# FFN second stage: pacing of the last two activation-block preparations, the spill of block NK-2 and the late second sums

A Trainium2 kernel in Tile, reviewed for correctness before it was run.

## The reference

~~~python
import math
import jax, jax.numpy as jnp
from jax import lax
import numpy as np
D_MODEL = 1024
BATCH = 1
SEQ = 512
DEPTH = 1
BRANCH_WIDTH = D_MODEL
N_BRANCH = 3
EPS = 1e-6
NEG_INF = -1e30
FORCED = 1e4
LRU_WIDTH = BRANCH_WIDTH
LRU_BLOCKS = 8
LRU_BLOCK = LRU_WIDTH // LRU_BLOCKS
CONV_WIDTH = 4
LRU_C = 8.0
NSA_HEADS = 16
NSA_KV_HEADS = 4
NSA_GROUP = NSA_HEADS // NSA_KV_HEADS
NSA_HEAD_DIM = BRANCH_WIDTH // NSA_HEADS
NSA_WIDTH = NSA_HEADS * NSA_HEAD_DIM
CMP_BLOCK = 32
CMP_STRIDE = 16
CMP_HIDDEN = 256
SLC_BLOCK = 64
SLC_TOP_N = 8
SLC_Q_BLOCK = 64
WINDOW = 256
Q_BLOCK = 128
GLA_HEADS = 4
GLA_KEY_WIDTH = D_MODEL // 2
GLA_VALUE_WIDTH = BRANCH_WIDTH
GLA_DK = GLA_KEY_WIDTH // GLA_HEADS
GLA_DV = GLA_VALUE_WIDTH // GLA_HEADS
GLA_GATE_RANK = 16
GLA_TAU = 16.0
GLA_CHUNK = 32
REL_BUCKETS = 32
REL_MAX_EXACT = 16
REL_MAX_DIST = 128
D_FF = -(-8 * D_MODEL // (3 * 256)) * 256
IN_SIZES = (
    LRU_WIDTH,
    LRU_WIDTH,
    NSA_WIDTH,
    6 * NSA_KV_HEADS * NSA_HEAD_DIM,
    3 * NSA_HEADS,
    GLA_KEY_WIDTH,
    GLA_KEY_WIDTH,
    GLA_VALUE_WIDTH,
    GLA_VALUE_WIDTH,
    GLA_GATE_RANK,
    N_BRANCH * D_MODEL,
)
IN_WIDTH = sum(IN_SIZES)
kernel_name = "hybrid_rglru_nsa_gla_block"
def rms_norm(x, g):
    xf = x.astype(jnp.float32)
    y = xf * lax.rsqrt(jnp.mean(xf * xf, axis=-1, keepdims=True) + EPS)
    return (y * g.astype(jnp.float32)).astype(x.dtype)
def rel_bucket(dist):
    n = jnp.maximum(dist, 0)
    nf = jnp.maximum(n, REL_MAX_EXACT).astype(jnp.float32)
    large = REL_MAX_EXACT + (jnp.log(nf / REL_MAX_EXACT) / math.log(REL_MAX_DIST / REL_MAX_EXACT)
                             * (REL_BUCKETS - REL_MAX_EXACT)).astype(jnp.int32)
    large = jnp.minimum(large, REL_BUCKETS - 1)
    return jnp.where(n < REL_MAX_EXACT, n, large)
def rglru_mixer(xa, ga, conv_w, conv_b, w_gates, b_gates, lam):
    B_, S_, _ = xa.shape
    f32 = jnp.float32
    xc = lax.conv_general_dilated(
        xa, conv_w[:, None, :].astype(xa.dtype), window_strides=(1,),
        padding=[(CONV_WIDTH - 1, 0)], dimension_numbers=("NWC", "WIO", "NWC"),
        feature_group_count=LRU_WIDTH) + conv_b
    xb = xc.reshape(B_, S_, LRU_BLOCKS, LRU_BLOCK)
    gates = jnp.einsum("bsnc,knce->kbsne", xb, w_gates).reshape(2, B_, S_, LRU_WIDTH) + b_gates[:, None, None, :]
    r = jax.nn.sigmoid(gates[0].astype(f32))
    i = jax.nn.sigmoid(gates[1].astype(f32))
    log_a = -LRU_C * r * jax.nn.softplus(-lam.astype(f32))
    a = jnp.exp(log_a)
    u = jnp.sqrt(-jnp.expm1(2.0 * log_a)) * (i * xc.astype(f32))
    def combine(left, right):
        a1, b1 = left
        a2, b2 = right
        return a1 * a2, a2 * b1 + b2
    _, h = lax.associative_scan(combine, (a, u), axis=1)
    return h.astype(xa.dtype) * jax.nn.gelu(ga)
def compress_blocks(t, pos_emb, w1, w2):
    B_, G_, S_, hd = t.shape
    r = CMP_BLOCK // CMP_STRIDE
    n_cmp = S_ // CMP_STRIDE - r + 1
    ch = t.reshape(B_, G_, S_ // CMP_STRIDE, CMP_STRIDE, hd)
    blocks = jnp.concatenate([ch[:, :, j:j + n_cmp] for j in range(r)], axis=3) + pos_emb
    return jax.nn.gelu(blocks.reshape(B_, G_, n_cmp, CMP_BLOCK * hd) @ w1) @ w2
def nsa_mixer(q, kv, gate, rel_table, cmp_pos, cmp_w1, cmp_w2):
    B_, S_, _ = q.shape
    G, R, hd = NSA_KV_HEADS, NSA_GROUP, NSA_HEAD_DIM
    f32 = jnp.float32
    q = q.reshape(B_, S_, G, R, hd).transpose(0, 2, 3, 1, 4) * (hd ** -0.5)
    kv = kv.reshape(B_, S_, 6, G, hd).transpose(2, 0, 3, 1, 4)
    k_cmp, v_cmp, k_slc, v_slc, k_win, v_win = kv[0], kv[1], kv[2], kv[3], kv[4], kv[5]
    tbl = rel_table.reshape(REL_BUCKETS, G, R)
    pos = jnp.arange(S_)
    kc = compress_blocks(k_cmp, cmp_pos[0], cmp_w1[0], cmp_w2[0])
    vc = compress_blocks(v_cmp, cmp_pos[1], cmp_w1[1], cmp_w2[1])
    n_cmp = kc.shape[2]
    cmp_end = jnp.arange(n_cmp) * CMP_STRIDE + CMP_BLOCK - 1
    valid_c = cmp_end[None, :] <= pos[:, None]
    bias_c = tbl[rel_bucket(pos[:, None] - cmp_end[None, :])].transpose(2, 3, 0, 1)
    logit_c = jnp.einsum("bgrsd,bgcd->bgrsc", q, kc).astype(f32) + bias_c
    p_c = jax.nn.softmax(jnp.where(valid_c, logit_c, NEG_INF), axis=-1) * valid_c
    o_cmp = jnp.einsum("bgrsc,bgcd->bgrsd", p_c.astype(q.dtype), vc)
    n_slc = S_ // SLC_BLOCK
    top_n = min(SLC_TOP_N, n_slc)
    slc_start = jnp.arange(n_slc) * SLC_BLOCK
    cmp_start = cmp_end - (CMP_BLOCK - 1)
    overlap = jnp.clip(jnp.minimum(cmp_start[:, None] + CMP_BLOCK, slc_start[None, :] + SLC_BLOCK)
                       - jnp.maximum(cmp_start[:, None], slc_start[None, :]), 0).astype(f32) / CMP_BLOCK
    imp = jnp.einsum("bgrsc,cj->bgsj", p_c, overlap)
    blk = jnp.arange(n_slc)[None, :]
    cur = (pos // SLC_BLOCK)[:, None]
    forced = (blk == 0) | (blk == cur) | (blk == cur - 1)
    score = jnp.where(forced, FORCED, jnp.where(blk <= cur, imp, -FORCED))
    _, sel = lax.top_k(score, top_n)
    kb = k_slc.reshape(B_, G, n_slc, SLC_BLOCK, hd)
    vb = v_slc.reshape(B_, G, n_slc, SLC_BLOCK, hd)
    nqs = S_ // SLC_Q_BLOCK
    q_blk = q.reshape(B_, G, R, nqs, SLC_Q_BLOCK, hd).transpose(3, 0, 1, 2, 4, 5)
    sel_blk = sel.reshape(B_, G, nqs, SLC_Q_BLOCK, top_n).transpose(2, 0, 1, 3, 4)
    bi = jnp.arange(B_)[:, None, None, None]
    gi = jnp.arange(G)[None, :, None, None]
    gi5 = jnp.arange(G)[None, :, None, None, None]
    tbl_g = tbl.transpose(1, 0, 2)
    def slc_block(args):
        qb, sb, start = args
        ks = kb[bi, gi, sb]
        vs = vb[bi, gi, sb]
        tq = start + jnp.arange(SLC_Q_BLOCK)
        tk = sb[..., None] * SLC_BLOCK + jnp.arange(SLC_BLOCK)
        dist = tq[:, None, None] - tk
        bias = tbl_g[gi5, rel_bucket(dist)].transpose(0, 1, 5, 2, 3, 4)
        logit = jnp.einsum("bgrqd,bgqnld->bgrqnl", qb, ks).astype(f32) + bias
        logit = jnp.where((dist >= 0)[:, :, None], logit, NEG_INF)
        p = jax.nn.softmax(logit.reshape(B_, G, R, SLC_Q_BLOCK, top_n * SLC_BLOCK), axis=-1)
        p = p.reshape(B_, G, R, SLC_Q_BLOCK, top_n, SLC_BLOCK)
        return jnp.einsum("bgrqnl,bgqnld->bgrqd", p.astype(qb.dtype), vs)
    o_slc = lax.map(slc_block, (q_blk, sel_blk, jnp.arange(nqs) * SLC_Q_BLOCK))
    o_slc = o_slc.transpose(1, 2, 3, 0, 4, 5).reshape(B_, G, R, S_, hd)
    nqb = S_ // Q_BLOCK
    nband = WINDOW // Q_BLOCK + 1
    def band(t):
        tp = jnp.pad(t, ((0, 0), (0, 0), ((nband - 1) * Q_BLOCK, 0), (0, 0)))
        tb = tp.reshape(B_, G, nqb + nband - 1, Q_BLOCK, hd)
        return jnp.concatenate([tb[:, :, j:j + nqb] for j in range(nband)], axis=3)
    kw, vw = band(k_win), band(v_win)
    qi = jnp.arange(Q_BLOCK)
    kj = jnp.arange(nband * Q_BLOCK)
    dist_w = (nband - 1) * Q_BLOCK + qi[:, None] - kj[None, :]
    key_pos = jnp.arange(nqb)[:, None] * Q_BLOCK - (nband - 1) * Q_BLOCK + kj[None, :]
    mask_w = ((dist_w >= 0) & (dist_w < WINDOW))[None] & (key_pos >= 0)[:, None, :]
    bias_w = tbl[rel_bucket(dist_w)].transpose(2, 3, 0, 1)[:, :, None]
    qw = q.reshape(B_, G, R, nqb, Q_BLOCK, hd)
    logit_w = jnp.einsum("bgrnqd,bgnkd->bgrnqk", qw, kw).astype(f32) + bias_w
    p_w = jax.nn.softmax(jnp.where(mask_w, logit_w, NEG_INF), axis=-1)
    o_win = jnp.einsum("bgrnqk,bgnkd->bgrnqd", p_w.astype(q.dtype), vw).reshape(B_, G, R, S_, hd)
    g = jax.nn.sigmoid(gate).reshape(B_, S_, 3, G, R).transpose(2, 0, 3, 4, 1)[..., None]
    o = g[0] * o_cmp + g[1] * o_slc + g[2] * o_win
    return o.transpose(0, 3, 1, 2, 4).reshape(B_, S_, NSA_WIDTH)
def gla_mixer(q, k, v, og, lr, wa2, ba, norm_g):
    B_, S_, _ = q.shape
    f32 = jnp.float32
    nc = S_ // GLA_CHUNK
    log_alpha = jax.nn.log_sigmoid((lr @ wa2 + ba).astype(f32)) / GLA_TAU
    def heads(t, d):
        return t.reshape(B_, nc, GLA_CHUNK, GLA_HEADS, d).transpose(1, 0, 3, 2, 4).astype(f32)
    qh = heads(q, GLA_DK) * (GLA_DK ** -0.5)
    kh = heads(k, GLA_DK)
    vh = heads(v, GLA_DV)
    b = jnp.cumsum(heads(log_alpha, GLA_DK), axis=3)
    q_t = qh * jnp.exp(b)
    k_t = kh * jnp.exp(-b)
    b_last = b[:, :, :, -1:]
    k_end = kh * jnp.exp(b_last - b)
    decay = jnp.exp(b_last[:, :, :, 0])
    causal = jnp.tril(jnp.ones((GLA_CHUNK, GLA_CHUNK), bool))
    att = jnp.where(causal, jnp.einsum("nbhcd,nbhsd->nbhcs", q_t, k_t), 0.0)
    o_intra = jnp.einsum("nbhcs,nbhse->nbhce", att, vh)
    def step(state, xs):
        q_c, ke_c, v_c, dec_c = xs
        o = jnp.einsum("bhcd,bhde->bhce", q_c, state)
        state = state * dec_c[..., None] + jnp.einsum("bhcd,bhce->bhde", ke_c, v_c)
        return state, o
    s0 = jnp.zeros((B_, GLA_HEADS, GLA_DK, GLA_DV), f32)
    _, o_inter = lax.scan(step, s0, (q_t, k_end, vh, decay))
    o = rms_norm(o_intra + o_inter, norm_g)
    o = o.transpose(1, 0, 3, 2, 4).reshape(B_, S_, GLA_VALUE_WIDTH)
    return o.astype(og.dtype) * jax.nn.silu(og)
def hybrid_layer(x, rel_table, norm_g, w_in, conv_w, conv_b, lru_w_gates, lru_b_gates, lru_lambda,
                 cmp_pos, cmp_w1, cmp_w2, gla_wa2, gla_ba, gla_norm, w_branch, w_out, w_ffn_in, w_ffn_out):
    B_, S_, D_ = x.shape
    h = rms_norm(x, norm_g[0])
    proj = h @ w_in
    cuts, acc = [], 0
    for size in IN_SIZES[:-1]:
        acc += size
        cuts.append(acc)
    (lru_x, lru_g, nsa_q, nsa_kv, nsa_gate, gla_q, gla_k, gla_v, gla_og, gla_lr,
     merge_logit) = jnp.split(proj, cuts, axis=-1)
    y_a = rglru_mixer(lru_x, lru_g, conv_w, conv_b, lru_w_gates, lru_b_gates, lru_lambda)
    y_b = nsa_mixer(nsa_q, nsa_kv, nsa_gate, rel_table, cmp_pos, cmp_w1, cmp_w2)
    y_c = gla_mixer(gla_q, gla_k, gla_v, gla_og, gla_lr, gla_wa2, gla_ba, gla_norm)
    gates = jax.nn.sigmoid(merge_logit.reshape(B_, S_, N_BRANCH, D_))
    merged = (gates[:, :, 0] * (y_a @ w_branch[0])
              + gates[:, :, 1] * (y_b @ w_branch[1])
              + gates[:, :, 2] * (y_c @ w_branch[2]))
    x = x + rms_norm(merged @ w_out, norm_g[1])
    h = rms_norm(x, norm_g[2])
    gt, up = jnp.split(h @ w_ffn_in, 2, axis=-1)
    x = x + rms_norm((jax.nn.silu(gt) * up) @ w_ffn_out, norm_g[3])
    return x
def setup_inputs(seed: int = 0) -> dict:
    key = jax.random.key(seed)
    ks = jax.random.split(key, 20)
    f32 = jnp.float32
    def nrm(k, shape, scale):
        return jax.random.normal(k, shape, f32) * scale
    u = jax.random.uniform(ks[8], (DEPTH, LRU_WIDTH), f32, 0.9, 0.999)
    s = u ** (1.0 / LRU_C)
    return {
        "x": nrm(ks[0], (BATCH, SEQ, D_MODEL), 1.0),
        "rel_table": nrm(ks[1], (REL_BUCKETS, NSA_HEADS), 0.5),
        "norm_g": 1.0 + nrm(ks[2], (DEPTH, 4, D_MODEL), 0.05),
        "w_in": nrm(ks[3], (DEPTH, D_MODEL, IN_WIDTH), D_MODEL ** -0.5),
        "conv_w": nrm(ks[4], (DEPTH, CONV_WIDTH, LRU_WIDTH), CONV_WIDTH ** -0.5),
        "conv_b": nrm(ks[5], (DEPTH, LRU_WIDTH), 0.01),
        "lru_w_gates": nrm(ks[6], (DEPTH, 2, LRU_BLOCKS, LRU_BLOCK, LRU_BLOCK), LRU_BLOCK ** -0.5),
        "lru_b_gates": nrm(ks[7], (DEPTH, 2, LRU_WIDTH), 0.01),
        "lru_lambda": jnp.log(s) - jnp.log1p(-s),
        "cmp_pos": nrm(ks[9], (DEPTH, 2, CMP_BLOCK, NSA_HEAD_DIM), 0.1),
        "cmp_w1": nrm(ks[10], (DEPTH, 2, CMP_BLOCK * NSA_HEAD_DIM, CMP_HIDDEN), (CMP_BLOCK * NSA_HEAD_DIM) ** -0.5),
        "cmp_w2": nrm(ks[11], (DEPTH, 2, CMP_HIDDEN, NSA_HEAD_DIM), CMP_HIDDEN ** -0.5),
        "gla_wa2": nrm(ks[12], (DEPTH, GLA_GATE_RANK, GLA_KEY_WIDTH), GLA_GATE_RANK ** -0.5),
        "gla_ba": 1.0 + nrm(ks[13], (DEPTH, GLA_KEY_WIDTH), 0.5),
        "gla_norm": 1.0 + nrm(ks[14], (DEPTH, GLA_DV), 0.05),
        "w_branch": nrm(ks[15], (DEPTH, N_BRANCH, BRANCH_WIDTH, D_MODEL), BRANCH_WIDTH ** -0.5),
        "w_out": nrm(ks[16], (DEPTH, D_MODEL, D_MODEL), D_MODEL ** -0.5),
        "w_ffn_in": nrm(ks[17], (DEPTH, D_MODEL, 2 * D_FF), D_MODEL ** -0.5),
        "w_ffn_out": nrm(ks[18], (DEPTH, D_FF, D_MODEL), D_FF ** -0.5),
    }
def reference(x, rel_table, norm_g, w_in, conv_w, conv_b, lru_w_gates, lru_b_gates, lru_lambda,
              cmp_pos, cmp_w1, cmp_w2, gla_wa2, gla_ba, gla_norm, w_branch, w_out, w_ffn_in, w_ffn_out):
    for l in range(DEPTH):
        x = hybrid_layer(x, rel_table, norm_g[l], w_in[l], conv_w[l], conv_b[l], lru_w_gates[l],
                         lru_b_gates[l], lru_lambda[l], cmp_pos[l], cmp_w1[l], cmp_w2[l],
                         gla_wa2[l], gla_ba[l], gla_norm[l], w_branch[l], w_out[l],
                         w_ffn_in[l], w_ffn_out[l])
    return x
_drawn_inputs = setup_inputs
def setup_inputs(seed=0):
    import zlib
    import numpy as np
    out = dict(_drawn_inputs(seed))
    spreads = {}
    factors = {'lru_b_gates': 31.647}
    for name, (base, spread) in spreads.items():
        noise = np.random.default_rng([zlib.crc32(name.encode()), seed]).standard_normal(out[name].shape)
        drawn = base * np.exp(spread * noise) if base else spread * noise
        out[name] = __import__('jax').numpy.asarray(drawn.astype(out[name].dtype))
    for name, factor in factors.items():
        out[name] = (out[name] * factor).astype(out[name].dtype)
    return out
~~~

## The kernel before

This version passed the check below.

Parts that the change does not touch are left out, as marked.

~~~python
import math
from contextlib import ExitStack
import numpy as np
import concourse.bass as bass
import concourse.tile as tile
from concourse import mybir
from concourse._compat import with_exitstack
F32 = mybir.dt.float32
F32R = mybir.dt.float32r
I32 = mybir.dt.int32
AF = mybir.ActivationFunctionType
OP = mybir.AluOpType
AX = mybir.AxisListType
PSUM = bass.MemoryType.PSUM
DRAM = bass.MemoryType.DRAM
S, D, DFF = 512, 1024, 2816
TB = S // 128
EPS = 1e-6
NEG = -1e30
G, R, HD = 4, 4, 64
NCMP = 31
CH = 32
GELU_C = math.sqrt(2.0 / math.pi)
LRU_X, LRU_G, NSA_Q, NSA_KV = 0, 1024, 2048, 3072
NSA_GATE, GLA_Q, GLA_K, GLA_V, GLA_OG, GLA_LR, MERGE = 4608, 4656, 5168, 5680, 6704, 7728, 7744
INW = 10816
K_CMP, V_CMP, K_SLC, V_SLC, K_WIN, V_WIN = (NSA_KV + 256 * i for i in range(6))
JMAX = 511
LINE = 640
WARM, WARM2 = 16, 6
ZC = (2, 3)
QORD = (0, 3, 1, 2)
NQ, NP1, NP2, NPSB, NBIAS = 4, 3, 3, 5, 4
WMAX = 383
WLINE = 512
# ... lines 36 to 48 left out
def hybrid_block_kernel(ctx, tc, x, rel_table, norm_g, w_in, conv_w, conv_b, lru_w_gates, lru_b_gates,
# ... lines 50 to 57 left out
    consts = ctx.enter_context(tc.tile_pool(name="consts", bufs=1))
    wpool = ctx.enter_context(tc.tile_pool(name="wpool", bufs=3))
    dram = ctx.enter_context(tc.tile_pool(name="dram", bufs=1, space=DRAM))
    state = {"lo": 0}
    def load_raw(aps, tag="wraw"):
        raw = wpool.tile([128, 1024], F32, name="wraw")
# ... lines 64 to 66 left out
    def split_w(raw, lo_eng):
        hi = wpool.tile([128, 1024], F32R, name="whi")
        lo = wpool.tile([128, 1024], F32R, name="wlo")
# ... lines 70 to 95 left out
    def psum_t(pools=None):
        return [p.tile([128, S], F32, name="gps", tag=t) for p, t in (pools or gpools)]
    def psum_tok():
        ps = [p.tile([128, 2, 256], F32, name="gps", tag=t) for p, t in gpools]
# ... lines 100 to 138 left out
    ident = consts.tile([128, 128], F32)
    ii = consts.tile([128, 64], F32)
    blkmask = consts.tile([128, 4], F32)
    validc = consts.tile([128, 1], F32)
    cst = consts.tile([128, 4], F32)
    g0 = consts.tile([128, 8], F32)
    par = consts.tile([128, 128], F32)
# ... lines 146 to 149 left out
    hp = ctx.enter_context(tc.tile_pool(name="hp", bufs=1))
    hh = hp.tile([128, 8, S], F32R, name="hh")
    hl = hp.tile([128, 8, S], F32R, name="hl")
    hT = (hh, hl)
    def rstd_of(ss, n, pool):
        w = ss.shape[1]
        m = pool.tile([128, w], F32, name="rs_m", bufs=2)
        r = pool.tile([128, w], F32, name="rs_r", bufs=2)
        t = pool.tile([128, w], F32, name="rs_t", bufs=2)
# ... lines 159 to 169 left out
    def transpose_split(src, tb, dst, pool, tag):
        dh, dl = dst
        for q4 in range(2):
            ps = pool.tile([128, 4, 128], F32, name="tps", tag=tag)
# ... lines 174 to 181 left out
    pg = psum_ctx.enter_context(tc.tile_pool(name="pg", bufs=1, space=PSUM))
    pa = psum_ctx.enter_context(tc.tile_pool(name="pa", bufs=4, space=PSUM))
    pt = psum_ctx.enter_context(tc.tile_pool(name="pt", bufs=2, space=PSUM))
    po = psum_ctx.enter_context(tc.tile_pool(name="po", bufs=1, space=PSUM))
    gpools = [(pg, "g"), (po, "o")]
    smallT = consts.tile([128, S], F32R)
    gates = consts.tile([128, TB, 48], F32)
    yfc = tc.tile_pool(name="yf", bufs=1, side="right")
    yf = yfc.__enter__()
    mo = tc.tile_pool(name="mo", bufs=1, side="right")
    mo_pool = mo.__enter__()
    line_d = dram.tile([16, LINE + WLINE], F32, name="line_d")
    NK = DFF // 256
    rows_d = dram.tile([DFF // 2, D], F32, name="rows_d")
    cols_d = dram.tile([DFF, D // 2], F32, name="cols_d")
    x1_d = dram.tile([128, TB, D], F32, name="x1_d")
    t_d = [dram.tile([512, DFF], F32, name=f"t{i}_d") for i in range(1, 5)]
    raw2_d = dram.tile([128, NK - 1, 3, 256], F32, name="raw2_d")
    M = mo_pool.tile([128, 8, S], F32, name="M")
    with tc.tile_pool(name="pre", bufs=1) as pp:
        xts = [pp.tile([128, D], F32, name=f"xt{tb}") for tb in range(TB)]
# ... lines 203 to 209 left out
        g8 = pp.tile([8, 128], F32, name="g8")
        a_.dma_start(g8, dap(norm_g, 0, [[128, 8], [1, 128]]))
        wz = pp.tile([128, 128], F32, name="wz")
        v_.memset(wz, 0.0)
        a_.activation(cst[:, 2:3], cst[:, 0:1], AF.Sqrt)
        gp8 = po.tile([128, 128], F32, name="gp8", tag="o")
# ... lines 216 to 219 left out
        tps = [[p.tile([128, 2, 256], F32, name="tps", tag=t) for p, t in banks] for banks in
               (((pa, "a"), (pa, "a"), (pa, "a"), (pa, "a")), ((pt, "pt"), (pt, "pt"), (pa, "a"), (pa, "a")))]
        ck = []
        def ck_cast(kh):
            hi = wpool.tile([128, 1024], F32R, name="whi")
            lo = wpool.tile([128, 1024], F32R, name="wlo")
# ... lines 226 to 231 left out
        with tc.manual_schedule(engines={mybir.EngineType.PE, mybir.EngineType.DVE, mybir.EngineType.Activation}):
            ps0 = psum_t()
            ms, rs_ = [], []
            def square(tb):
                ss = pp.tile([128, 1], F32, name=f"ss{tb}")
                jk = pp.tile([128, D], F32, name="jk")
                a_.activation(jk, xts[tb], AF.Square, accum_out=ss)
                m = pp.tile([128, 1], F32, name=f"m{tb}")
                v_.tensor_scalar(m, ss, 1.0 / D, EPS, op0=OP.mult, op1=OP.add)
                ms.append(m)
            def root(tb):
                r = pp.tile([128, 1], F32, name=f"r{tb}")
                a_.activation(r, ms[tb], AF.Sqrt)
                rs_.append(r)
            def scale(tb):
                xt, m, r = xts[tb], ms[tb], rs_[tb]
                t = pp.tile([128, 1], F32, name=f"t{tb}")
# ... lines 249 to 314 left out
    def small_consts(pp):
        v_.tensor_tensor(ii, ident[:, 0:64], ident[:, 64:128], op=OP.add)
        b32 = pp.tile([128, 4], F32, name="b32")
        b32b = pp.tile([128, 4], F32, name="b32b")
# ... lines 319 to 322 left out
        pi = pp.tile([128, 1], F32, name="pi")
        g_.iota(pi, pattern=[[0, 1]], base=96, channel_multiplier=-1, allow_small_or_imprecise_dtypes=True)
        v_.tensor_scalar(validc, pi, 0.0, None, op0=OP.is_ge)
    def small_inputs(pp):
        ws = pp.tile([128, 8, 64], F32, name="ws", tag="psb", bufs=NPSB)
        sy.dma_start(ws[:, :, 0:16], dap(w_in, GLA_LR, [[INW, 128], [128 * INW, 8], [1, 16]]))
        sy.dma_start(ws[:, :, 16:64], dap(w_in, NSA_GATE, [[INW, 128], [128 * INW, 8], [1, 48]]))
        pr = pp.tile([128, 128], F32, name="pr", tag="psb", bufs=NPSB)
# ... lines 331 to 337 left out
        tb33 = pp.tile([33, 16], F32, name="tb33")
# ... lines 339 to 341 left out
        for c0, n in ((0, LINE), (LINE, WLINE)):
            t = pp.tile([33, n], F32, name="selt", tag="bias", bufs=NBIAS)
# ... lines 344 to 346 left out
    def small_params(pp, ws, pr, tb33, selt):
        pps = pt.tile([128, 128], F32, name="pps", tag="pt")
        pe.transpose(pps, pr, ident)
        v_.tensor_copy(par, pps)
        for (c0, n), t in zip(((0, LINE), (LINE, WLINE)), selt):
            line = pp.tile([16, n], F32, name="line", tag="bias", bufs=NBIAS)
            for c in range(0, n, 512):
                m = min(512, n - c)
                lps = pt.tile([128, 512], F32, name="lps", tag="pt")
# ... lines 356 to 358 left out
    def small_proj(pp, ws):
        w2 = pp.tile([128, 8, 128], F32R, name="ws2", tag="p1", bufs=NP1)
        v_.tensor_copy(w2[:, :, 0:64], ws)
        v_.tensor_tensor(w2[:, :, 64:128], ws, f(w2[:, :, 0:64]), op=OP.subtract)
        sps = pa.tile([128, S], F32, name="sps", tag="a")
# ... lines 364 to 366 left out
        gps = pt.tile([128, TB, 64], F32, name="gtps", tag="pt")
        srev = pp.tile([128, TB, 128], F32, name="srev", tag="psb", bufs=NPSB)
# ... lines 369 to 372 left out
        lr = pp.tile([16, S], F32, name="lr", tag="t_o", bufs=2)
# ... lines 374 to 380 left out
    yb = yf.tile([128, 2, R, S], F32, name="yf")
# ... lines 382 to 386 left out
    ap_ = actx.enter_context(tc.tile_pool(name="att", bufs=1))
    KW = 2 * S + 64
    KH = [ap_.tile([128, KW], F32R, name=f"kh{i}") for i in range(2)]
    KL = [ap_.tile([128, KW], F32R, name=f"kl{i}") for i in range(2)]
    VV = [ap_.tile([128, TB, 256], F32, name=f"vv{i}") for i in range(2)]
    VC = ap_.tile([128, G, HD], F32, name="vc")
    PC = [ap_.tile([128, 128], F32, name=f"pc{i}") for i in range(TB)]
# ... lines 394 to 400 left out
    def cmp_blocks(kind, x2):
        pos = par[:, 68 + 16 * kind:84 + 16 * kind]
        xp = []
        for jh in range(2):
            t = ap_.tile([128, 8, G, 32], F32, name="xp", tag="p1", bufs=NP1)
# ... lines 406 to 420 left out
    def cmp_mlp(kind, hid):
        ge = ap_.tile([128, 2, 128], F32, name="ge", tag="t_o", bufs=2)
        for hb in range(2):
            sq = ap_.tile([128, 128], F32, name="gsq", tag="psb", bufs=NPSB)
# ... lines 425 to 430 left out
    def cmp_out(kind, ge):
        w2t = ap_.tile([128, 2, 128], F32, name="w2t")
# ... lines 433 to 435 left out
        if kind == 0:
            ps = pa.tile([128, 128], F32, name="kcps", tag="a")
# ... lines 438 to 447 left out
        else:
            ps = pa.tile([128, HD], F32, name="vcps", tag="a")
# ... lines 450 to 462 left out
    def feed(jobs):
# ... lines 464 to 481 left out
        for i, (segs, evac, tok) in enumerate(jobs):
            two = pcs[2 * i:2 * i + 2]
            for n in range(2):
                ps = pg.tile([128, S], F32, name="gps", tag="g")
# ... lines 486 to 511 left out
    def q_job(gp, r2):
        def evac(ps, n):
            q = qs_[gp, 2 * r2 + n] = ap_.tile([128, 2, S], F32R, name="q", bufs=NQ)
# ... lines 515 to 523 left out
    def do(jb):
        segs, evac, tok = jb
        ch = chunk(w_in, 0, INW, segs)
        if tok:
            ps = [p.tile([128, 2, 256], F32, name="gps", tag=t) for p, t in gpools]
# ... lines 529 to 536 left out
    def load_bias(gp, r):
        for gi in range(2):
            b = ap_.tile([128, S + 384], F32, name="bias", bufs=NBIAS)
# ... lines 540 to 546 left out
    HALF = [slice(gi * 64, gi * 64 + 64) for gi in range(2)]
    def att_scores(gp, r, qb):
# ... lines 549 to 557 left out
        p1 = ap_.tile([128, 2, S], F32, name="p1", bufs=NP1)
        p2 = ap_.tile([128, 2, 384], F32, name="p2", bufs=NP2)
        pc = PC[qb]
        mx = ap_.tile([128, 3, 2], F32, name="mx", bufs=3)
        sm = ap_.tile([128, 3, 2], F32, name="sm", bufs=3)
        sc = ap_.tile([128, 3, 2], F32, name="sc", bufs=3)
        s1, s2 = [[pa.tile([128, S], F32, name=nm, tag="a") for _ in range(2)] for nm in ("s1", "s2")]
# ... lines 565 to 592 left out
    def att_turn(gp, r, qb, probs, out):
# ... lines 594 to 596 left out
        for u in range(0, len(blocks), 2):
            tps = pt.tile([128, 2, 2, 128], F32, name="ptp", tag="pt")
            psb = ap_.tile([128, 2, 2, 128], F32, name="psb", bufs=NPSB)
# ... lines 600 to 615 left out
    def att_out(gp, r, qb, blocks):
        first, last = qb == QORD[0], qb == QORD[-1]
        if first:
            opss[0] = po.tile([128, S], F32, name="ops", tag="o")
# ... lines 620 to 632 left out
    x2 = [ap_.tile([128, G, S // 2], F32, name="x2", tag="q", bufs=NQ) for _ in range(2)]
# ... lines 634 to 638 left out
    hids = [[pa.tile([128, 128], F32, name="hid", tag="a") for _ in range(2)]]
# ... lines 640 to 652 left out
    hids.append([pa.tile([128, 128], F32, name="hid", tag="a") for _ in range(2)])
# ... lines 654 to 665 left out
    probs, turned = {}, {}
    steps = [8] + [4] * len(its) + [8]
    with tc.manual_schedule(engines={mybir.EngineType.PE, mybir.EngineType.DVE, mybir.EngineType.Activation,
                                     mybir.EngineType.SP}):
        for i in range(len(its) + 2):
# ... lines 671 to 678 left out
            if 0 < i <= len(its):
                turned[i - 1] = []
                turn = att_turn(*its[i - 1], probs.pop(i - 1), turned[i - 1])
            first = steps[i] // 2
            for _ in range(first):
                next(work, None)
            for j in range(steps[i] - first):
                next(turn, None)
                if j == 0 and i < len(its):
# ... lines 688 to 695 left out
    class Banks:
        def __init__(self, *pools):
            self.pools, self.i = pools, -1
        def tile(self, shape, dt, name, tag):
            self.i += 1
            p, t = self.pools[self.i % len(self.pools)]
            return p.tile(shape, dt, name=name, tag=t)
    pg, pa = Banks((pa, "a")), Banks((pg, "g"), (po, "o"))
    gpools = [(pg, "g"), (pg, "g")]
    yp = mctx.enter_context(tc.tile_pool(name="yp", bufs=1))
    mp = mctx.enter_context(tc.tile_pool(name="mp", bufs=1))
# ... lines 707 to 710 left out
    def new_y(src):
        Y[:] = [yp.tile([128, 8, S], F32R, name="yh"), yp.tile([128, 8, S], F32R, name="yl"), src]
    Y, L, Z = [], {}, {}
# ... lines 714 to 763 left out
    tick = mp.tile([128, 1], F32, name="tick")
# ... lines 765 to 793 left out
    def stream_vog(act, *after):
        ps = [pg.tile([128, S], F32, name="gps", tag="g") for _ in range(TB)]
# ... lines 796 to 815 left out
    ya = mp.tile([128, 8, S], F32, name="ya")
    wr = mp.tile([16, 512], F32, name="wr", tag="sg", bufs=2)
    wa = mp.tile([128, 512], F32R, name="wa", tag="sg", bufs=2)
    BB = [mp.tile([128, S], F32, name=f"bb{h}") for h in range(4)]
    lctx = ExitStack()
    lp = lctx.enter_context(tc.tile_pool(name="lru", bufs=1))
    new_y(yb.rearrange("p g r t -> p (g r) t"))
    def log1p_small(e, pool, w):
        u = pool.tile([128, w], F32, name="lp_u")
        l = pool.tile([128, w], F32, name="lp_l")
        m = pool.tile([128, w], F32, name="lp_m")
# ... lines 827 to 837 left out
    sp8 = lp.tile([128, 8], F32, name="sp8")
    sn8 = lp.tile([128, 8], F32, name="sn8")
    e8 = lp.tile([128, 8], F32, name="e8")
    sy.dma_start(wr, gla_wa2[0])
    def lru_params():
# ... lines 843 to 846 left out
        cmask = Z["mask"] = mp.tile([128, S], F32, name="cmask", tag="sg", bufs=2)
# ... lines 848 to 856 left out
    def gate_weights(cp):
        raw = lp.tile([128, 2, 2, 128], F32, name="gwr")
# ... lines 859 to 861 left out
        gwh = lp.tile([128, 2, 2, 128], F32R, name="gwh")
        gwl = lp.tile([128, 2, 2, 128], F32R, name="gwl")
# ... lines 864 to 866 left out
    def conv(cp, pss, then=None):
        xh = lp.tile([128, 2, S], F32R, name="xh")
        xl = lp.tile([128, 2, S], F32R, name="xl")
        xc = lp.tile([128, 2, S], F32, name="xc")
# ... lines 871 to 885 left out
    def gelu_in(pss):
        th = L["th"] = lp.tile([128, 2, S], F32, name="th")
        g2 = L["g2"] = lp.tile([128, 2, S], F32, name="g2")
        ga = L["ga"] = lp.tile([128, 2, S], F32, name="ga")
# ... lines 890 to 893 left out
    def gate_products(cp):
        rr = L["rr"] = lp.tile([128, 2, S], F32, name="rr")
        ii_ = L["ii"] = lp.tile([128, 2, S], F32, name="ii_")
        gwh, gwl = L["gw"]
        for j in range(2):
            for kk, o in ((0, rr), (1, ii_)):
                ct = 2 * cp + j
                ps = pt.tile([128, S], F32, name="rips", tag="pt") if kk else pa.tile([128, S], F32, name="rips", tag="a")
# ... lines 902 to 912 left out
    def lru_exp(cp):
        a2 = L["a2"] = lp.tile([128, 2, S], F32, name="a2")
# ... lines 915 to 926 left out
    def z_products():
        t = yf.tile([128, 8, S], F32, name="yf")
        Z["e"] = [t[:, h] for h in range(4)]
        for h in range(4):
            ps = pa.tile([128, S], F32, name="zps", tag="a") if h < 2 else pt.tile([128, S], F32, name="zps", tag="pt")
# ... lines 932 to 969 left out
    gp_ = gctx.enter_context(tc.tile_pool(name="gla", bufs=1))
    def gla_exp(h):
        B = BB[h]
        Bc = B.rearrange("p (n c) -> p n c", c=CH)
        eb, en, ee = [gp_.tile([128, S], F32, name=n) for n in ("eb", "en", "ee")]
# ... lines 975 to 980 left out
    def gla_qk(psq, psk, eb, KT, KE):
        d = eb.rearrange("p (b n c) -> p b n c", b=4, c=CH)[:, :, :, 31]
        QT = gp_.tile([128, 4, 7, CH], F32, name="qt")
        QS = gp_.tile([128, 4, 4, CH], F32, name="qs", bufs=2)
# ... lines 985 to 989 left out
        sfx = gp_.tile([128, 4, 5], F32, name="sfx")
# ... lines 991 to 996 left out
        KS = gp_.tile([128, 3, 4, CH], F32, name="ks")
# ... lines 998 to 1003 left out
    def gla_scores(at, QT, KS, KT, KE):
        atf = at.rearrange("p b n c -> p b (n c)")
        ps = pa.tile([128, 4, 128], F32, name="atps", tag="a")
# ... lines 1007 to 1010 left out
        tps = pt.tile([128, 3, 128], F32, name="kstp", tag="pt")
        for b2 in range(2):
            ps = pa.tile([128, 2, 6, CH], F32, name="itps", tag="a")
# ... lines 1014 to 1024 left out
        KST = gp_.tile([128, 3, 128], F32, name="kst")
        v_.tensor_copy(KST, tps)
        return KST
    def gla_state(KST, V, sfx):
        ST = gp_.tile([128, 3, 256], F32, name="st")
        kv = [pa.tile([128, 2, 256], F32, name="kvps", tag="a") for _ in range(2)]
# ... lines 1031 to 1037 left out
    def gla_out(at, QS, ST, V):
        atf = at.rearrange("p b n c -> p b (n c)")
        O = gp_.tile([128, TB, 256], F32, name="go")
        ss = gp_.tile([128, TB], F32, name="gss")
        jk = gp_.tile([128, 256], F32, name="gjk")
        for b2 in range(2):
            po_ = pt.tile([128, 2, 256], F32, name="ops2", tag="pt")
# ... lines 1045 to 1053 left out
    def gla_gate(O, ss, sg):
        rs = rstd_of(ss, 256, gp_)
        yt = gp_.tile([128, TB, 256], F32, name="gyt")
# ... lines 1057 to 1059 left out
    def gla_turn(h, yt):
        for j in range(2):
            tp = pt.tile([128, S], F32, name="ytp", tag="pt")
# ... lines 1063 to 1065 left out
    gnb = gp_.tile([128, 256], F32, name="gnb")
    sy.dma_start(gnb, dap(gla_norm, 0, [[0, 128], [1, 256]]))
    cb = gp_.tile([128, 4, 32], F32, name="cb")
    AT = [gp_.tile([128, 4, 4, 32], F32, name=f"at{i}") for i in range(2)]
# ... lines 1070 to 1077 left out
    yc = yf.tile([128, 8, S], F32, name="yf")
    G_ = {}
# ... lines 1080 to 1085 left out
    for h in range(4):
# ... lines 1087 to 1098 left out
        V = gp_.tile([128, TB, 256], F32, name="gv")
        sg = gp_.tile([128, TB, 256], F32, name="gsg")
# ... lines 1101 to 1104 left out
        KST = gla_scores(AT[h % 2], QT, KS, *e_[1:])
# ... lines 1106 to 1108 left out
    def merge_stream(i, last):
        for c in range(4):
# ... lines 1111 to 1117 left out
            sgs = [mp.tile([128, S], F32, name="sg", bufs=2) for _ in range(2)]
# ... lines 1119 to 1129 left out
            if first:
                gla_turn(3, yt)
                gctx.close()
                mtp = mtc.enter_context(tc.tile_pool(name="mtp", bufs=1, side="right"))
                mT.extend(mtp.tile([128, 8, S], F32R, name=n) for n in ("mth", "mtl"))
# ... lines 1135 to 1138 left out
    x1 = yf.tile([128, TB, D], F32, name="yf")
    octx = ExitStack()
    wop = octx.enter_context(tc.tile_pool(name="wop", bufs=1))
    xp_ = octx.enter_context(tc.tile_pool(name="mix", bufs=1))
    gb1 = xp_.tile([128, D], F32, name="gb1")
    gb2 = xp_.tile([128, D], F32, name="gb2")
# ... lines 1145 to 1147 left out
    def wo_piece(i):
# ... lines 1149 to 1153 left out
        else:
            hi = wop.tile([128, 1024], F32R, name=f"woh{i}")
            lo = wop.tile([128, 1024], F32R, name=f"wol{i}")
# ... lines 1157 to 1165 left out
    def wo_psum():
        return [pg.tile([128, 512], F32, name="gps", tag="g") for _ in range(2)]
    def norm_half(tb, hf, ps):
        if hf == 0:
            mixes[tb] = xp_.tile([128, D], F32, name="mix", bufs=3)
            ssms[tb] = xp_.tile([128, 2], F32, name="ssm", bufs=3)
        jk = xp_.tile([128, 512], F32, name="mjk", bufs=1)
        a_.activation(jk, ps, AF.Square, accum_out=ssms[tb][:, hf:hf + 1])
        v_.tensor_tensor(mixes[tb][:, hf * 512:hf * 512 + 512], ps, gb1[:, hf * 512:hf * 512 + 512], op=OP.mult)
    def norm_in(tbs, pss):
        ss = xp_.tile([128, len(tbs)], F32, name="ss1", bufs=2)
# ... lines 1177 to 1181 left out
    def norm_x(tbs, ss):
        rs = rstd_of(ss, D, xp_)
        ss = xp_.tile([128, len(tbs)], F32, name="ss2", bufs=2)
        for i, tb in enumerate(tbs):
            v_.scalar_tensor_tensor(x1[:, tb], mixes[tb], rs[:, i:i + 1], x1[:, tb], op0=OP.mult, op1=OP.add)
            jk = xp_.tile([128, D], F32, name="mjk2", bufs=1)
# ... lines 1188 to 1210 left out
    h2 = [hp.tile([128, 8, S], F32R, name=n) for n in ("hh", "hl")]
# ... lines 1212 to 1228 left out
    kept = mo_pool.tile([128, 4, 1024], F32R, name="fw", tag="M", bufs=1)
# ... lines 1230 to 1250 left out
            norm_out((2,), s2)
        if i in (3, 6):
            fw.append(ffn_piece(js[1], i // 4))
        if i == 4:
            norm_half(3, 0, ps[0])
    pss = [wo_psum() for _ in range(2)]
    s3 = norm_in((3,), ps[1:])
    part(pss[0], fw[0], 0, t0, True, False)
    turn(2)
    s3 = norm_x((3,), s3)
    norm_out((3,), s3)
    part(pss[0], fw[1], 1, t0, False, False)
    part(pss[1], fw[2], 0, t0, True, False)
    part(pss[1], fw[3], 1, t0, False, False)
    fw.append(ffn_piece(js[2], 0))
    turn(3)
    pss.append([pa.tile([128, 512], F32, name="gps", tag="a") for _ in range(2)])
    part(pss[2], fw[4], 0, t0, True, False)
    for tb in range(TB):
        sy.dma_start(x1_d[:, tb], x1[:, tb])
    octx.close()
    mtc.close()
    fp = ctx.enter_context(tc.tile_pool(name="ffn", bufs=1))
    fictx = ExitStack()
    fi = fictx.enter_context(tc.tile_pool(name="ffi", bufs=1, side="right"))
    LS1, LS2 = {}, {}
    NLS = 6
    fixed = {}
    def ls_tile(k):
        if k < NLS:
            return fp.tile([128, 2, 4, 256], F32R, name="ls", bufs=NLS)
        if k % 2 == 0:
            p, t = ((mo_pool, "M"), (yf, "yf"))[k // 2 - NLS // 2]
            fixed[k // 2] = p.tile([128, 2, 2, 4, 256], F32R, name="lsf", tag=t)
        return fixed[k // 2][:, k % 2]
    def am_tile():
        return fp.tile([128, 7, 256], F32, name="am", bufs=2)
    def first_sums(t):
        A = t[:, 3:7]
        v_.tensor_tensor(t[:, 0:2], A[:, 0:2], A[:, 3:4].to_broadcast([128, 2, 256]), op=OP.subtract)
        v_.tensor_tensor(t[:, 2], A[:, 2], A[:, 0], op=OP.subtract)
    def second_sums(t):
        A = t[:, 3:7]
        v_.tensor_tensor(t[:, 0:2], A[:, 1:3], A[:, 0:4:3], op=OP.subtract)
        a_.copy(t[:, 2], A[:, 3])
    def split_hi(t, src, n):
        a_.copy(t[:, 0, :n], src)
    def split_lo(t, src, n):
        v_.tensor_tensor(t[:, 1, :n], src, f(t[:, 0, :n]), op=OP.subtract)
    ams, sgs, ys = {}, {}, {}
    def ffn_gate(q, ps):
        sg = sgs[q] = fp.tile([128, S], F32, name="fsg", bufs=2)
        a_.activation(sg, ps, AF.Silu)
    def am_of(q):
        k, u = divmod(q, 2)
        if u == 0:
            ams[k] = am_tile()
        return ams[k][:, 3 + 2 * u:5 + 2 * u].rearrange("p a t -> p (a t)")
    def ffn_mul(q, pu):
        v_.tensor_tensor(am_of(q), sgs.pop(q), pu, op=OP.mult)
    def prep(k):
        t = ams[k]
        def out_():
            second_sums(t)
        def hi():
            LS1[k] = ls_tile(k) if k < NK - 1 else HP[0][:, 0]
            split_hi(LS1[k], t[:, 0:4], 4)
        def away():
            if k < NK - 1:
                sy.dma_start(raw2_d[:, k], t[:, 0:3])
        wait = [lambda: None] * 2 if k < NK - 2 else []
        return [lambda: first_sums(t), hi, lambda: split_lo(LS1[k], t[:, 0:4], 4), out_] + wait + [away]
    E = {e: fi.tile([128, 2, 4, 256], F32R, name=f"e{e}") for e in (1, 2, 4)}
    e3 = [fi.tile([128, 2, 256], F32, name="fy", bufs=2) for _ in range(2)]
    def quarter(p, i, j, c):
        return f(h2[p][:, 4 * j + 2 * c:4 * j + 2 * c + 2, (t0, t1)[i]])
    def e_steps(c):
        def q(p, i, j):
            return quarter(p, i, j, c)
        def tmp():
            return fi.tile([128, 2, 256], F32, name="et", bufs=2)
        kk = slice(2 * c, 2 * c + 2)
        x = e3[c]
        w = {}
        def sub(n, p, a, b):
            if n not in w:
                w[n] = tmp()
            v_.tensor_tensor(w[n], q(p, *a), q(p, *b), op=OP.subtract)
        def minus(n, a, b):
            w[n] = tmp()
            v_.scalar_tensor_tensor(w[n], q(0, *a), -1.0, b(), op0=OP.mult, op1=OP.subtract)
        def low(n, a):
            v_.tensor_tensor(w[n], w[n], q(1, *a), op=OP.subtract)
            a_.copy(E[n][:, 0, kk], w[n])
        def lo(n):
            v_.tensor_tensor(E[n][:, 1, kk], w[n], f(E[n][:, 0, kk]), op=OP.subtract)
        def e1_sum():
            v_.tensor_tensor(w[1], w[1], w["y"], op=OP.add)
            a_.copy(E[1][:, 0, kk], w[1])
        a11, a12, a21, a22 = (0, 0), (0, 1), (1, 0), (1, 1)
        return [lambda: v_.tensor_tensor(x, q(0, *a11), q(0, *a21), op=OP.subtract),
                lambda: sub("x", 1, a11, a21),
                lambda: v_.tensor_tensor(x, x, w["x"], op=OP.add),
                lambda: minus(2, a22, lambda: x),
                lambda: low(2, a22),
                lambda: minus(4, a12, lambda: w[2]),
                lambda: lo(2),
                lambda: low(4, a12),
                lambda: sub(1, 0, a22, a21),
                lambda: lo(4),
                lambda: sub("y", 1, a22, a21),
                e1_sum,
                lambda: lo(1)]
    esteps = e_steps(0) + e_steps(1)
    def e_do(n):
        for _ in range(min(n, len(esteps))):
            esteps.pop(0)()
    W2 = 2 * DFF
    def quarter_of(name, j):
        if name[0] == "B":
            return dap(w_ffn_in, (int(name[1]) - 1) * 512 * W2 + (int(name[2]) - 1) * DFF + j * 128,
                       [[W2, 128], [128 * W2, 4], [1, 128]])
        return t_d[int(name[1]) - 1].rearrange("(k p) c -> p k c", p=128)[:, :, j * 128:j * 128 + 128]
    NPL = 4
    OPS = {"P1": "B11", "P2": "B21", "P3": "B22", "P4": "T4", "P5": "T1", "P6": "T2", "P7": "T3"}
    seq = []
    for q in range(NPL, 2 * NK):
        seq += [("P5", q), ("P1", q)] + ([("P7", q - 1)] if q > NPL else []) + [("P2", q), ("P3", q)]
        seq += ([("P4", q - 1)] if q > NPL else []) + [("P6", q)]
    seq += [("P7", 2 * NK - 1), ("P4", 2 * NK - 1)]
    floads = [lambda j=js[q], kh=kh: ffn_raw(j, kh) for q, kh in ((2, 1), (3, 0), (3, 1))]
    def quarters(two):
        return load_raw([(lambda t, i=i: t[:, i * 512:i * 512 + 512].rearrange("p (k c) -> p k c", k=4),
                          quarter_of(OPS[op], js[q])) for i, (op, q) in enumerate(two)])
    floads += [lambda s=s: quarters(seq[s:s + 2]) for s in range(0, len(seq), 2)]
    fq = []
    late = []
    def lows():
        while late:
            late.pop(0)()
    def f_cast(i):
        if i >= len(floads) + 2:
            return
        if i < len(floads):
            raw = floads[i]()
            hi = wpool.tile([128, 1024], F32R, name="whi")
# ... lines 1397 to 1400 left out
    def f_lo(i):
        lows()
        if i < len(floads):
            raw, hi = fq[i]
            lo = wpool.tile([128, 1024], F32R, name="wlo")
# ... lines 1406 to 1425 left out
    LSP = []
    held = []
    def lsp():
        if LSP and not held:
            LSP.pop(0)()
    fi_ = [0]
    for q in range(2, NPL):
        ps = psum_t() if q > 2 else pss[2]
        for kh in range(q == 2, 2):
# ... lines 1435 to 1450 left out
            if q == 3 and kh == 0:
                ffn_mul(2, ps2)
            lsp()
            e_do(2)
            f_lo(i + 2)
            lsp()
            e_do(3)
        ffn_gate(q, ps[0])
# ... lines 1459 to 1462 left out
    def product(op, q, hi, lo):
        A = op in ("P1", "P6", "P7", "P4")
        if op == "P1":
            bank["A", q] = pg.tile([128, S], F32, name="wa", tag="g")
        elif op == "P5":
            bank["C", q] = pg.tile([128, S], F32, name="wc", tag="g")
        elif op == "P2":
            bank["B", q] = pa.tile([128, S], F32, name="wb", tag="a")
# ... lines 1471 to 1485 left out
    def keep(n, q, b, bufs):
        t = saved[n, q] = fi.tile([128, 256], F32, name=n, bufs=bufs)
        a_.copy(t, bank[b, q][:, 0:256])
    def y_half(q, i, b, n):
        if q not in ys:
            ys[q] = fi.tile([128, 2, 256], F32, name="fy", bufs=2)
        v_.tensor_tensor(ys[q][:, i], bank[b, q][:, 0:256], saved[n, q], op=OP.add)
    def after(op, q):
# ... lines 1494 to 1497 left out
        elif op == "P1":
            keep("p1", q, "A", 1)
            lsp()
        elif op == "P7":
            y_half(q, 1, "A", "p5")
            if q < 2 * NK - 1:
                lsp()
        elif op == "P2":
            sg = sgs[q] = fp.tile([128, S], F32, name="fsg", bufs=2)
            v_.tensor_tensor(sg[:, 0:256], bank["B", q][:, 0:256], saved["p1", q], op=OP.add)
            lsp()
        elif op == "P3":
            a_.activation(sgs[q][:, 0:256], sgs[q][:, 0:256], AF.Silu)
            lsp()
        elif op == "P4":
            a_.activation(sgs[q][:, 256:512], bank["A", q][:, 0:256], AF.Silu)
# ... lines 1514 to 1530 left out
    HP = []
    raws = [0]
    def raw_tile():
        i = raws[0]
        raws[0] += 1
        if i < 14 or i % 5 < 3:
            return wpool.tile([128, 1024], F32, name="wraw")
        return am_tile()[:, 0:4].rearrange("p a t -> p (a t)")
    def split_u(raw, n=1024):
        hi = wpool.tile([128, 1024], F32R, name="whi")
        lw = wpool.tile([128, 1024], F32R, name="wlo")
# ... lines 1542 to 1567 left out
    NP = (NK + 1) // 2
# ... lines 1569 to 1603 left out
    p2, p5 = [[p.tile([128, 512], F32, name="acc", tag=n) for _ in range(2)] for p, n in ((pa, "a"), (pt, "pt"))]
    lows()
    use(p5, LS1[0], 2, done[0], 1, 0)
    y_half(2 * NK - 1, 0, "C", "u2")
    winograd(len(seq) - 2)
    after(*seq[-2])
    use(p2, LS1[0], 1, done[0], 0, 0)
    winograd(len(seq) - 1)
    after(*seq[-1])
    weights()
    fictx.close()
    fctx = ExitStack()
    fr = fctx.enter_context(tc.tile_pool(name="ffr", bufs=1, side="right"))
    gb3 = fr.tile([128, D], F32, name="gb3")
    ssf = fp.tile([128, TB, 2], F32, name="ssf")
    raw2 = {}
    def fetch2(k):
        if k < NK - 1:
            raw2[k] = fr.tile([128, 3, 256], F32, name="r2", bufs=4)
            sy.dma_start(raw2[k], raw2_d[:, k])
    def second(k):
        LS2[k] = ls_tile(k) if k < NK - 1 else HP[0][:, 1]
        r = raw2[k] if k < NK - 1 else ams[k][:, 0:3]
        split_hi(LS2[k], r, 3)
        split_lo(LS2[k], r, 3)
    HP += [hp.tile([128, 2, 2, 4, 256], F32R, name=n) for n in ("hh", "hl")]
    C = [f(HP[1]).rearrange("p a b c t -> p (a b c t)")[:, tb * D:tb * D + D] for tb in range(TB)]
    c0, c1 = slice(0, 512), slice(512, 1024)
    gained, xres, rss = {}, {}, {}
    def half(name, i):
        return fr.tile([128, 512], F32, name=f"{name}{i}")
    def gain(tb, hf):
        c = C[tb][:, hf * 512:hf * 512 + 512]
        o = gained[tb, hf] = fp.tile([128, 512], F32, name="fsg", bufs=2) if (hf == 0) == (tb < 2) else c
        jk = half("fjk", hf)
        a_.activation(jk, c, AF.Square, accum_out=ssf[:, tb, hf:hf + 1])
        v_.tensor_tensor(o, c, gb3[:, hf * 512:hf * 512 + 512], op=OP.mult)
    def mean(tb):
        ss = fp.tile([128, 1], F32, name="ss3", bufs=2)
        v_.tensor_tensor(ss, ssf[:, tb, 0:1], ssf[:, tb, 1:2], op=OP.add)
        m, r = [fp.tile([128, 1], F32, name=n, bufs=2) for n in ("rs_m", "rs_r")]
        v_.tensor_scalar(m, ss, 1.0 / D, EPS, op0=OP.mult, op1=OP.add)
        a_.activation(r, m, AF.Sqrt)
        rss[tb] = m, r
    def root(tb):
        m, r = rss[tb]
        t = fp.tile([128, 1], F32, name="rs_t", bufs=2)
        v_.reciprocal(r, r)
        v_.scalar_tensor_tensor(t, r, r[:, 0:1], m, op0=OP.mult, op1=OP.mult)
        v_.tensor_scalar(t, t, -0.5, 1.5, op0=OP.mult, op1=OP.add)
        v_.tensor_tensor(r, r, t, op=OP.mult)
    def store(tb, hf):
        c = slice(hf * 512, hf * 512 + 512)
        o = C[tb][:, c]
        v_.scalar_tensor_tensor(o, gained[tb, hf], rss[tb][1][:, 0:1], xres[tb, hf], op0=OP.mult, op1=OP.add)
        (a_ if (tb, hf) == (1, 1) else sy).dma_start(out[0, tb * 128:(tb + 1) * 128, c], o)
    def add(o, x_, y, op=OP.add):
        v_.tensor_tensor(o, x_, y, op=op)
    p3, p1 = [[pg.tile([128, 512], F32, name="acc", tag="g") for _ in range(2)] for _ in range(2)]
    p4, p6, p7 = p2, p5, p3
    for k in range(NK):
        if k:
            w = weights()
            use(p2, LS1[k], 1, w, 0, k)
            use(p5, LS1[k], 2, w, 1, k)
        if k == NK - 1:
            for tt in range(2):
                a_.copy(C[2 + tt][:, c0], p2[tt])
            for tt in range(2):
                a_.copy(C[tt][:, c0], p5[tt])
        w = weights()
        if k:
            if k == 1:
                fetch2(0)
            fetch2(k)
        use(p3, LS1[k], 3, w, 0, k)
        if k == 0:
            act(2 * NK - 1)
            held.clear()
            LSP += prep(NK - 1)
        lsp()
        if k:
            lsp()
        use(p1, LS1[k], 0, w, 1, k)
        if k > 1:
            second(k - 2)
        if k == 6:
            second(NK - 1)
            sy.dma_start(gb3, dap(norm_g, 3 * D, [[0, 128], [1, D]]))
        if k == NK - 1:
            a_.activation(cst[:, 2:3], cst[:, 0:1], AF.Sqrt)
    for p in range(NP):
        w = weights()
        for k in range(2 * p, min(2 * p + 2, NK)):
            use(p4, LS2[k], 2, w, k % 2, k)
        if p == 0:
            second(NK - 2)
        if p in (0, 1):
            add(C[p][:, c1], p3[p], C[p][:, c0])
            add(C[2 + p][:, c1], p3[p], C[2 + p][:, c0], OP.subtract)
        if p in (2, 3):
            add(C[p - 2][:, c0], p1[p - 2], C[p - 2][:, c0], OP.subtract)
            add(C[p][:, c1], p1[p - 2], C[p][:, c1])
    lastw = []
    for p in range(NP):
        w = weights()
        for k in range(2 * p, min(2 * p + 2, NK)):
            use(p6, LS2[k], 0, w, k % 2, k)
        if p in (0, 1):
            add(C[2 + p][:, c0], p4[p], C[2 + p][:, c0])
            gain(2 + p, 0)
        if p in (2, 3):
            add(C[p - 2][:, c0], p4[p - 2], C[p - 2][:, c0])
            gain(p - 2, 1)
        if p < 4:
            for i in (0, 1):
                xres[(p + 2) % 4, i] = half("xr", 2 * p + i)
                sy.dma_start(xres[(p + 2) % 4, i], x1_d[:, (p + 2) % 4, i * 512:i * 512 + 512])
        if p == 3:
            raw = raw_tile()
            sy.dma_start(raw[:, 0:512], cols_d[(2 * NK - 1) * 128:2 * NK * 128])
        if p == 4:
            lastw = [HP[0][:, 0, i].rearrange("p a t -> p (a t)") for i in range(2)]
            a_.copy(lastw[0][:, :512], raw[:, :512])
            v_.tensor_tensor(lastw[1][:, :512], raw[:, :512], f(lastw[0][:, :512]), op=OP.subtract)
    for p in range(NP - 3):
        w = weights()
        for k in range(2 * p, 2 * p + 2):
            use(p7, LS2[k], 1, w, k % 2, k)
        if p == 1:
            ahead(turns[0] + 3)
        if p in (0, 1):
            add(C[2 + p][:, c1], p6[p], C[2 + p][:, c1])
            if p:
                root(2)
            gain(2 + p, 1)
            mean(2 + p)
        if p == 2:
            store(2, 0)
            store(2, 1)
            root(3)
            store(3, 0)
            store(3, 1)
    w3 = [weights() for _ in range(2)] + [lastw]
    for tt in range(2):
        for k in range(2 * NP - 6, NK):
            use(p7, LS2[k], 1, w3[(k - 2 * NP + 6) // 2], k % 2, k, (tt,))
        add(C[tt][:, c0], p7[tt], C[tt][:, c0])
        gain(tt, 0)
        mean(tt)
        if tt == 0:
            root(0)
            store(0, 0)
    store(0, 1)
    root(1)
    store(1, 0)
    store(1, 1)
# ... lines 1761 to 1765 left out
_INS = ['x', 'rel_table', 'norm_g', 'w_in', 'conv_w', 'conv_b', 'lru_w_gates', 'lru_b_gates', 'lru_lambda', 'cmp_pos', 'cmp_w1', 'cmp_w2', 'gla_wa2', 'gla_ba', 'gla_norm', 'w_branch', 'w_out', 'w_ffn_in', 'w_ffn_out']
_OUTS = [((1, 512, 1024), 'float32')]
def kernel(**inputs):
# ... lines 1769 to 1775 left out
    for name, a in feed:
        a = np.ascontiguousarray(a)
        arrays[f"in_{name}_dram"] = a
        args.append(nc.dram_tensor(f"in_{name}_dram", a.shape, _mybir.dt.from_np(a.dtype), kind="ExternalInput").ap())
    for i, (shape, dtype) in enumerate(_OUTS):
        dt = _mybir.dt.from_np(np.dtype(dtype))
        args.append(nc.dram_tensor(f"out_{i}_dram", shape, dt, kind="ExternalOutput").ap())
# ... lines 1783 to 1787 left out
~~~

## The change

The change thins the side work in the first pass of the FFN output product, where preparation of the last two activation blocks is interleaved with matmuls. Each trip after the first now pops one preparation step instead of two. The store of block `NK - 2`'s second sums leaves `prep` and becomes an explicit DMA at trip 7. The second split of block `NK - 1` and the `gb3` load move from trip 6 to trip `NK - 2`, so that vector, scalar and DMA work spreads more evenly beside the matmuls.

~~~diff
--- before.py
+++ after.py
@@ -1317,10 +1317,10 @@
             split_hi(LS1[k], t[:, 0:4], 4)
         def away():
             if k < NK - 1:
                 sy.dma_start(raw2_d[:, k], t[:, 0:3])
-        wait = [lambda: None] * 2 if k < NK - 2 else []
-        return [lambda: first_sums(t), hi, lambda: split_lo(LS1[k], t[:, 0:4], 4), out_] + wait + [away]
+        steps = [lambda: first_sums(t), hi, lambda: split_lo(LS1[k], t[:, 0:4], 4), out_]
+        return steps + [lambda: None, lambda: None, away] if k < NK - 2 else steps
     E = {e: fi.tile([128, 2, 4, 256], F32R, name=f"e{e}") for e in (1, 2, 4)}
     e3 = [fi.tile([128, 2, 256], F32, name="fy", bufs=2) for _ in range(2)]
     def quarter(p, i, j, c):
         return f(h2[p][:, 4 * j + 2 * c:4 * j + 2 * c + 2, (t0, t1)[i]])
@@ -1681,14 +1681,14 @@
             act(2 * NK - 1)
             held.clear()
             LSP += prep(NK - 1)
         lsp()
-        if k:
-            lsp()
         use(p1, LS1[k], 0, w, 1, k)
         if k > 1:
             second(k - 2)
-        if k == 6:
+        if k == 7:
+            sy.dma_start(raw2_d[:, NK - 2], ams[NK - 2][:, 0:3])
+        if k == NK - 2:
             second(NK - 1)
             sy.dma_start(gb3, dap(norm_g, 3 * D, [[0, 128], [1, D]]))
         if k == NK - 1:
             a_.activation(cst[:, 2:3], cst[:, 0:1], AF.Sqrt)
~~~

## The check

The check is the build for the chip, then a run in the instruction-level simulator with its race detector on. The run must end, and the outputs must be finite and agree with the reference within bounds. The ways it can end:

A. it passes
B. a data race: two accesses to the same memory (SBUF, PSUM or DRAM) that nothing orders, a PSUM bank conflict among them
C. a semaphore race: a wait that different increments can meet, or an increment or clear that is not ordered with a wait and can change what the wait sees
D. deadlock or hang: instructions wait on each other for ever, whether the build finds the cycle, the simulator stops, or the run times out
E. NaN or inf turns up in an output or on the way
F. wrong values: finite, but they differ from the reference by more than the check allows
G. a read of memory that was never written or still holds another tile's data, or an access out of bounds
H. the build refuses the kernel: no space, an operand or instruction that the hardware rules do not allow, or a check of the builder such as low-precision accumulation
I. the chip stops the program with an error

## The review, before the run

With DFF = 2816, NK = 11. The change concerns blocks 9 and 10 and the loop `for k in range(NK)`.

**Step counts.** `prep(9)` and `prep(10)` now give four steps each. If all of `prep(9)` is still held at trip 0, eight steps pop in trips 0 to 7. `out_` of block 9 then falls at trip 3, `hi` of block 10 at trip 5 and `out_` of block 10 at trip 7.
- `LS1[9]` (needed at trip 9) and `LS1[10]` (trip 10) exist in time.
- The trip-7 DMA reads `ams[9][:, 0:3]` after `second_sums`.
- `second(NK - 1)` at trip 9 has two trips of slack.
- This holds for up to six leftover steps. The lines that fill `LSP` and set `held` are not shown. A leftover tail of `prep(8)` of more than two steps would eat the slack and could give wrong values.

**raw2_d.** Column 9 is stored at trip 7 and read by `fetch2(9)` at trip 9. It is a pool tile in DRAM, so the read is tracked against the write. Column 10 is never stored or fetched. Safe.

**LS2 slots.** `second(8)` at trip 10 replaces `fixed[4]` after the last use of `LS1[9]` at trip 9. `LS2[10]` is `HP[0][:, 1]`, disjoint from `LS1[10]`, and is first needed in the last `p4` piece. Safe.

**gb3.** It is loaded at trip 9 and first read by `gain` in the `p6` pass. Safe.

**PSUM and numerics.** The matmuls, their accumulation order and the banks are untouched. Values cannot change unless a step is read before it is traced.

**The `am` slots.** This place deserves the least trust. `am_tile` has `bufs=2`, and `ams[9]` and `ams[10]` fill both slots. The weight stream also draws from this tag: `if i < 14 or i % 5 < 3` sends raw 14 (14 % 5 = 4) to `am_tile()`, then 18, 19, 23 and 24.

Trip k consumes pieces 2k and 2k+1, so raw 14 feeds about the first `weights()` of trip 7. Being prefetched, it is loaded around trip 5 or 6. Even if the first two pieces bypass `raw_tile`, one piece of lookahead puts raw 14's load before the end of trip 7.

Before the change, `ams[9]` had its last reader, `away`, by about trip 2, and `ams[10]` had its last reader, `second(NK - 1)`, at trip 6. Both preceded the raw loads that took their slots, which explains the threshold 14.

After the change, the last reader of `ams[9]` is the DMA at the end of trip 7, and that of `ams[10]` is at trip 9. Raw 14 therefore needs a slot whose release is traced after it. The threshold was not moved.

Whether raw 14's wait for that slot is fatal depends on SP order. The raw loads are probably `sy` DMAs, and the spill certainly is. If SP keeps code order, raw 14's load waits for `ams[9]` to be released, while the spill that releases it sits behind that load on SP. That is a cycle, and it would be found at build.

If SP may issue ready work early, the spill goes first. It needs only `out_(9)`, which depends on none of the later weights. Raw 18 can then reuse raw 14's slot, raw 19 follows, and no cycle remains, as long as the two are never live together.

The attention section lists SP in `tc.manual_schedule`; no such line is visible around the FFN. The FFN code is nevertheless written for fixed order: two empty steps before `away`, the `late` list, `lo` steps delayed by one op in `e_steps`, and an untied `AF.Sqrt` warm-up at trip `NK - 1`. These favour in-order engines.

**Races.** Tracked dependencies cover every moved access, and no manual semaphore is involved.

Chances: A 0.42, B 0.01, C 0.01, D 0.47, E 0.01, F 0.04, G 0.02, H 0.02, I 0.00.

Forecast: D

## The result

The version deadlocked.

~~~text
DeadlockException: Deadlock detected!
Tile am_11098 (needed by I-11100, InstDMACopy from kernel.py::1552) is waiting for a slot of tag 'am' (without tag= or offset=, a tile's tag is its name) of pool 'ffn' (bufs=2); all of that tag's slots are held by am_10530, am_10786.
If the tiles on a line above must be live at the same time, raise bufs= for their tag or give some of them another tag.
  line 1783, in kernel: with _tile.TileContext(nc) as tc:
~~~

## The repair

A later version passed the same check. Against the failing version:

~~~diff
--- before.py
+++ after.py
@@ -1676,24 +1676,26 @@
             if k == 1:
                 fetch2(0)
             fetch2(k)
         use(p3, LS1[k], 3, w, 0, k)
         if k == 0:
             act(2 * NK - 1)
             held.clear()
             LSP += prep(NK - 1)
         lsp()
+        if k:
+            lsp()
         use(p1, LS1[k], 0, w, 1, k)
         if k > 1:
             second(k - 2)
-        if k == 7:
+        if k == 5:
             sy.dma_start(raw2_d[:, NK - 2], ams[NK - 2][:, 0:3])
-        if k == NK - 2:
+        if k == 6:
             second(NK - 1)
             sy.dma_start(gb3, dap(norm_g, 3 * D, [[0, 128], [1, D]]))
         if k == NK - 1:
             a_.activation(cst[:, 2:3], cst[:, 0:1], AF.Sqrt)
     for p in range(NP):
         w = weights()
         for k in range(2 * p, min(2 * p + 2, NK)):
             use(p4, LS2[k], 2, w, k % 2, k)
         if p == 0:
~~~

## Which parts matter

Each of these was run through the same check:

- only the part of the repair at lines 1685 to 1685 (from `use(p1, LS1[k], 0, w, 1, k)`) of the failing version: deadlocked, as before
- only the part of the repair at lines 1688 to 1690 (from `if k == 7:`) of the failing version: gave wrong values ("output 0 (1, 512, 1024): relative error 2.852e-01 (under 2e-2 is asked for); farthest at (0, 271, 980): -0.5004130601882935 for 3.1451754570007324")

## Why

**The fault.** Tag `am` has two slots (`bufs=2`). `am_tile()` has two kinds of user: the activation blocks `ams[k]`, and `raw_tile`, which borrows from the tag where `if i < 14 or i % 5 < 3` is false. The first such call is i = 14 (14 % 5 = 4), then 18, 19, 23 and 24. Blocks 9 and 10 (NK = 11) are the last activation blocks to use the tag.

The change kept this loan and the threshold 14, but held both blocks longer.
- **Block 9.** Its last reader was `away`, the fifth step of `prep(9)`. At one pop in trip 0 and two in each later trip, that was trip 2, if all five steps were still queued. It became the `sy.dma_start(raw2_d...)` under `if k == 7:`.
- **Block 10.** Its last reader, `second(NK - 1)`, went from trip 6 to trip 9 (`if k == NK - 2:`).

**The message.** The waiter is a DMA from line 1552, inside the left-out span that follows `raw_tile` and `split_u`. Among visible users of the tag, `ams[k]` is first written by a vector multiply (`ffn_mul`), so a DMA as first writer points to a `raw_tile` load.

By number, the holders `am_10530` and `am_10786` were created before `am_11098`. If the waiter is call 14, the holders are most likely blocks 9 and 10, the two tiles before it in the tag.

In code order the load then stands before the holders' last readers at trips 7 and 9. The load waits for a slot, and the slot is freed only by a reader written later. A cycle closes if those readers stand behind the load, or behind work that needs its weights, in an engine's order. Block 9's reader is a DMA on `sy`. Block 10's are a scalar copy and a vector subtract.

**The repair.** The runs of its parts separate two effects.
- Lines 1688 to 1690 (spill at trip 5, `second(NK - 1)` at trip 6) alone end the deadlock: that version ran to its outputs. They cure it, because both blocks are released earlier while `bufs=2` and the threshold stay.
- Those lines alone give wrong values (2.852e-01). With one pop per trip and all four steps of block 9 still queued, `out_` of block 10 is the eighth pop, in trip 7. `second(NK - 1)` at trip 6 then copies `ams[10][:, 0:3]` while it still holds the results of `first_sums`, which are finite but wrong.
- Line 1685 (the second `lsp()`) alone still deadlocks, so the slower pacing did not cause the cycle. With it, this loop has called `lsp()` nine times by the end of trip 4, enough for the eight steps of blocks 9 and 10, ahead of `second(NK - 1)`. With `second(NK - 1)` at trip 6 it is needed for the values.

The rewrite of `prep` without `away` stays in the passing version, so it is not the fault. The `gb3` load only moves along with `second(NK - 1)`; nothing shown ties it to either failure.

**Not settled.** The queue of the load at line 1552, its loop trip, and whether the late reader of block 9 or of block 10 alone would deadlock: trips 5 and 6 were not run apart. The number of steps in `LSP` at trip 0 is also left out. Raising `bufs` for `am`, as the tool suggests, was not run.

## On a chip

The build refuses this version, so no program reaches a chip. If an equivalent order of waits were issued by hand, it would be a set of waits that can never be met, which the Trainium skill's page "Debugging Trainium Hangs" gives as a kernel-level cause of hangs; no run on a chip is shown.

## The review in hindsight

The review was right. The deciding step was to list both users of the `am` tag and set their lifetimes against each other: "Raw 14 therefore needs a slot whose release is traced after it. The threshold was not moved." The tool's message fits: a DMA waiting for `am` with two earlier tiles in its slots.

Its remark that values hold "unless a step is read before it is traced" also names the condition that best explains the wrong values of the partial repair.

The other branch, where SP may reorder, supports much of the 0.42 for A: "Raw 18 can then reuse raw 14's slot, raw 19 follows, and no cycle remains." On its premise the step holds only if raws 18 and 19 are never live together: then block 9's slot passes from one borrowed load to the next, so none of them needs block 10's slot. It is the premise that the result speaks against. If the holders are blocks 9 and 10, block 9's spill had not been issued when the build stopped, although its data comes from `out_` of block 9, well before trip 7. That points to code order on SP, which the printed lines did not settle.

## What to carry to other kernels

When a change moves the last reader of a tile later, list every other user of that pool tag and find the next first write in code order: it must not need the slot before the moved reader can run. A helper that borrows slots from another buffer's tag after a fixed count, as `raw_tile` does, ties that count to those lifetimes. When moving a reader back earlier to free a slot, count again that its producer steps are traced first, because here the early readers alone gave wrong values.
